# A change to a kernel

A Trainium2 kernel in raw Bass. Each change is traced through the code before it is run; then its result is given, and at the end why.

## The inputs

From the reference program:

~~~python
D_MODEL = 1024
BATCH = 1
SEQ = 512
DEPTH = 1
DEC_BATCH = 8
DEC_SEQ = 8
PAST_LEN = 2048
PAGE_SIZE = 128
N_HEADS = 8
HEAD_DIM = 64
ATT_WIDTH = N_HEADS * HEAD_DIM
IDX_HEADS = 4
IDX_DIM = 64
TOP_K_MAX = 256
Q_BLOCK = 128
ROPE_THETA = 10000.0
POOL_WINDOWS = (2, 4, 8, 16)
POOL_GROUPS = 4
POOL_WIDTH = 512
POOL_GW = POOL_WIDTH // POOL_GROUPS
POOL_STATE = 15
N_EXPERTS = 64
TOP_K_EXPERTS = 8
N_GROUPS = 8
TOPK_GROUPS = 4
EXPERT_DIM = 256
SHARED_DIM = 256
ROUTED_SCALE = 2.5
PLE_DIM = 256
LN_EPS = 1e-5
DN_ALPHA = (2 * DEPTH) ** 0.25
DN_BETA = (8 * DEPTH) ** -0.25
IN_SIZES = (ATT_WIDTH, HEAD_DIM, HEAD_DIM, IDX_HEADS * IDX_DIM, IDX_DIM, IDX_HEADS, POOL_WIDTH, D_MODEL, D_MODEL)
IN_WIDTH = sum(IN_SIZES)
kernel_name = 'dsa_pool_hybrid_moe_step'
~~~

The reference program's inputs, by name, type and shape:

~~~text
x_prompt: float32 [1, 512, 1024]
x_sample: float32 [8, 8, 1024]
cache_k: float32 [1, 160, 128, 64]
cache_v: float32 [1, 160, 128, 64]
cache_kidx: float32 [1, 160, 128, 64]
state_pool: float32 [1, 8, 15, 512]
page_table: int32 [8, 16]
p_prompt: float32 [1, 1, 512, 256]
p_sample: float32 [1, 8, 8, 256]
w_in: float32 [1, 1024, 3524]
w_att_out: float32 [1, 512, 1024]
w_pool_grp: float32 [1, 4, 128, 128]
pool_scale: float32 [1, 512]
w_pool_out: float32 [1, 512, 1024]
w_out: float32 [1, 1024, 1024]
ln1_g: float32 [1, 1024]
ln1_b: float32 [1, 1024]
w_router: float32 [1, 1024, 64]
router_bias: float32 [1, 64]
w_exp13: float32 [1, 64, 1024, 512]
w_exp2: float32 [1, 64, 256, 1024]
w_sh13: float32 [1, 1024, 512]
w_sh2: float32 [1, 256, 1024]
ln2_g: float32 [1, 1024]
ln2_b: float32 [1, 1024]
w_ple_in: float32 [1, 256, 1024]
w_ple_gate: float32 [1, 1024, 1024]
~~~

## The kernel

This version passes the check below. Parts that the changes do not touch are left out, as marked.

~~~python
from contextlib import ExitStack
import concourse.bass as bass
from concourse import mybir
P = 128
D = 1024
KT = D // P
SEQ = 512
DB = 8
DT = 8
NS = DB * DT
NTOK = SEQ + NS
PAST = 2048
# ... lines 13 to 21 left out
NE = 64
TOPE = 8
# ... lines 24 to 45 left out
ROWS = [128, 128, 128, 128, 64]
IN_QUADRANT = [1, 3, 0, 2]
IDX_AT = [32 * IN_QUADRANT.index(i) for i in range(4)]
NT = len(ROWS)
LAST_ORDER = [0, 1, 2, 3, 4]
EARLY = 2
# ... lines 52 to 62 left out
def constants():
# ... lines 64 to 104 left out
    cs, sn = np.cos(ang.astype(np.float64)).astype(np.float32), np.sin(ang.astype(np.float64)).astype(np.float32)
    rot = np.zeros((NT * P, 2, HD), np.float32)
    rot[:NTOK, 0] = np.concatenate([cs, cs], 1)
# ... lines 108 to 114 left out
    add = lambda key, who: jobs.append((key, who))
# ... lines 116 to 221 left out
def build(nc, a, o):
# ... lines 223 to 234 left out
    with ctx:
        def sem(name):
            return ctx.enter_context(nc.semaphore(name))
        KB = 1024
        ARENA = 212800
        arena = ctx.enter_context(nc.sbuf_tensor("arena", [P, ARENA // 4], F32))
        def at(byte, width, rows=P):
            assert byte % 4 == 0 and byte + 4 * width <= ARENA, (byte, width)
            return arena[0:rows, byte // 4:byte // 4 + width]
        C0, SMALL, RING, GATE = 0, 7 * KB, 14 * KB, 46 * KB
        assert NCONST * 4 <= SMALL
        LG = GATE + 40 * KB
        SS = LG + 4 * SK * 4
# ... lines 248 to 250 left out
        QT = XT + 18 * KB
        PV = QT + 18 * KB
# ... lines 253 to 280 left out
        ring = [at(RING + 16 * KB * s, 4096) for s in range(2)]
        xs = at(GATE, NT * D).rearrange("p (t n) -> p t n", t=NT)
        xT = at(XT, KT * NTOK).rearrange("p (k n) -> p k n", k=KT)
        qT = at(QT, H * SEQ).rearrange("p (t h n) -> p t h n", t=4, h=H)
        qbd = at(GATE + 16 * KB, DB * P).rearrange("p (b q) -> p b q", b=DB)
        rowsR = at(PV, 2 * 9 * P).rearrange("p (s h d) -> p s h d", s=2, h=9)
        ropeA = at(PV + 10 * KB, 512)
        ropeB = at(PV + 12 * KB, 512)
# ... lines 289 to 291 left out
        knat = [at(where, NPG * P).rearrange("p (g d) -> p g d", g=NPG)
                for where in (GATE + 20 * KB, GATE + 28 * KB, PV + 14 * KB, PV + 22 * KB)]
        kkT = [at(GATE + 8 * KB * s, PAST) for s in range(2)]
# ... lines 295 to 298 left out
        logit = at(LG, 4 * SK).rearrange("p (c s) -> p c s", c=4)
        uext = at(PV, PG * 528).rearrange("p (g n) -> p g n", g=PG)
        uexs = at(PV + 8448, PG * DB * 23).rearrange("p (g b n) -> p g b n", g=PG, b=DB)
        win = [at(PV + 11392 + 2112 * s, 528) for s in range(2)]
        wins = [at(PV + 15616 + 736 * s, DB * 23).rearrange("p (b n) -> p b n", b=DB) for s in range(2)]
        wgrp = at(PV + 17152, PG * P).rearrange("p (g d) -> p g d", g=PG)
        poolT = at(PV + 19200, PG * NTOK).rearrange("p (g n) -> p g n", g=PG)
        pmt = [at(PV + 28416 + 2048 * s, 512) for s in range(2)]
        ust = at(GATE + 16 * KB, 1024).rearrange("p (s n) -> p s n", s=2)
        stnat = at(GATE + 36 * KB, 512, DB * PST)
        uflat = at(PV + 11392, PG * NS).rearrange("p (g n) -> p g n", g=PG)
        sga = at(PV, NT * D).rearrange("p (t n) -> p t n", t=NT)
        m = at(GATE + 20 * KB, NT * D).rearrange("p (t n) -> p t n", t=NT)
        values = [at(where, NPG * HD).rearrange("p (g d) -> p g d", d=HD)
                  for where in (PV + 20 * KB, PV + 24 * KB, PV + 28 * KB, GATE + 16 * KB, QT, QT + 4 * KB, QT + 8 * KB, QT + 12 * KB)]
        probs = [at(REL + 2 * KB * s, 512) for s in range(3)]
        attnT = at(GATE, 4 * NTOK).rearrange("p (k n) -> p k n", k=4)
        att = at(GATE + 9216, 512)
        probsT = [at(GATE + 11264 + 2 * KB * s, 512) for s in range(2)]
# ... lines 318 to 322 left out
        XR = LG + 48 * KB
        mtmp = [at(XR + 20 * KB + 2 * KB * s, 512) for s in range(2)]
        TILE_AT = {3: 0, 2: 4 * KB, 4: 8 * KB, 0: 10 * KB, 1: 14 * KB}
        mT = [at(GATE + TILE_AT[t], KT * ROWS[t]).rearrange("p (k n) -> p k n", k=KT) for t in range(NT)]
        hT = mT
        xr = at(XR, NT * D).rearrange("p (t n) -> p t n", t=NT)
        lng, lnb = at(PV + 20 * KB, D), at(PV + 24 * KB, D)
        wrout = at(PV + 28 * KB, KT * NE).rearrange("p (k e) -> p k e", k=KT)
        rbias = at(PV + 30 * KB, NE)
        stat6 = at(PV + 30 * KB + 256, 12).rearrange("p (c k) -> p c k", c=2)
        mv = at(PV + 30 * KB + 320, 2 * NT).rearrange("p (t k) -> p t k", t=NT)
        rstd = at(PV + 30 * KB + 384, NT)
        R0 = PV + 8 * KB
# ... lines 336 to 349 left out
        incl = at(R0 + 4208, NE)
        gpart = at(R0 + 4464, NE)
        SHARED_AT = {4: PV + 20 * KB, 0: PV + 21 * KB, 1: GATE + 19 * KB, 2: GATE + 19 * KB, 3: GATE + 19 * KB}
        shsig = [at(SHARED_AT[t], ED) for t in range(NT)]
        shact = shsig
        SHARED_T_AT = {4: RING + 28 * KB, 0: RING + 28 * KB + 512, 1: RING + 29 * KB + 512, 2: RING + 30 * KB + 512, 3: GATE + 18 * KB}
        shaT = [at(SHARED_T_AT[t], 2 * ROWS[t]).rearrange("p (k n) -> p k n", k=2) for t in range(NT)]
        VF = 9
        V8 = at(SMALL, NT * NE * VF // 2).bitcast(BF16).rearrange("p (t e k) -> p t e k", t=NT, e=NE)
        posm = at(RING + 24 * KB + 1280, NT * NE).rearrange("p (t e) -> p t e", t=NT)
        UNROLL = 6
        meta = at(SMALL + 6400, UNROLL * 4).rearrange("p (s k) -> p s k", s=UNROLL)
        metai = meta.bitcast(U32)
        fields = at(SMALL + 6672, 2 * VF).rearrange("p (s k) -> p s k", s=2)
        meta3 = at(SMALL + 6640, 6).rearrange("p (s k) -> p s k", s=2)
        w13 = [at(LG + 16 * KB * s, KT * 512).rearrange("p (k n) -> p k n", k=KT) for s in range(4)]
        w13_rows = [at(LG + 16 * KB * s, KT * 512)for s in range(4)]
        w2_rows = [at(LG + (64 + 8 * s) * KB, 2 * D) for s in range(4)]
        w2 = [at(LG + (64 + 8 * s) * KB, 2 * D).rearrange("p (k n) -> p k n", k=2) for s in range(4)]
        ov_w13, ov_w2 = w13[3], w2[3]
        xg = [at(PV + (8 + 4 * s) * KB, D) for s in range(2)]
        xg_cols = [x.rearrange("p (j k a) -> p k j a", j=4, k=KT) for x in xg]
        hp = xr
        xgT = [at(PV + (16 + 4 * s) * KB, D).rearrange("p (k n) -> p k n", k=KT) for s in range(2)]
        ye = [at(PV + 24 * KB, D), at(GATE + 8 * KB, D)]
        onehot = [at(RING + 24 * KB + 2560 * s, NT * P // 2).bitcast(BF16).rearrange("p (t n) -> p t n", t=NT) for s in range(2)]
        esig = [at(GATE + (12 + s) * KB, ED) for s in range(2)]
        eact = [at(GATE + (14 + s) * KB, ED) for s in range(2)]
        posm2 = at(PV + 29 * KB + 512, NT * NE).rearrange("p (t e) -> p t e", t=NT)
        onehot2 = at(PV + 28 * KB, NT * P // 2).bitcast(BF16).rearrange("p (t n) -> p t n", t=NT)
        eactT = [at(GATE + (16 + s) * KB, 2 * P).rearrange("p (k n) -> p k n", k=2) for s in range(2)]
        esig2, eact2 = at(GATE + 8 * KB, ED), at(GATE + 9 * KB, ED)
        eactT2 = at(GATE + 10 * KB, 2 * P).rearrange("p (k n) -> p k n", k=2)
        regroup = at(SMALL + 5760, P // 2).bitcast(BF16)
        spread_list = [at(SMALL + 6016 + 16 * s, 4).bitcast(BF16).rearrange("p (i j) -> p i j", i=2) for s in range(2)]
        pieces = at(SMALL + 6048, UNROLL * 4).bitcast(U32).rearrange("p (s j) -> p s j", s=UNROLL)
        longest = at(SMALL + 6560, 8, 1)
        blocks_f = at(SMALL + 6592, 8, 1)
        blocks_i = at(SMALL + 6628, 1, 1).bitcast(I32)
        wo1 = at(LG + 72 * KB, KT * 512).rearrange("p (k n) -> p k n", k=KT)
        yu = [at(where, D) for where in [LG + 16 * KB + 4 * KB * i for i in range(4)] + [GATE + 4 * KB, PV + 20 * KB]]
        y_pair = [[at(GATE, D), at(PV + 28 * KB, D)], [at(PV + 16 * KB, D), at(PV + 24 * KB, D)]]
        ylate = [at(LG + 32 * KB, (TOPE - EARLY) * D).rearrange("p (j n) -> p j n", j=TOPE - EARLY)]
        y_place = [[ylate[0][:, j, :] for j in range(TOPE - EARLY)], yu]
        wpin = at(LG, 2 * D).rearrange("p (k n) -> p k n", k=2)
        g2, b2 = at(LG + 56 * KB, D), at(LG + 60 * KB, D)
        h2T = [at(PV + (8 + 4 * s) * KB, D).rearrange("p (k n) -> p k n", k=KT) for s in range(2)]
        pnat = at(LG + 8 * KB, NT * PLE).rearrange("p (t n) -> p t n", t=NT)
        peT = at(LG + 64 * KB, 2 * NTOK).rearrange("p (k n) -> p k n", k=2)
        sg = [at(GATE + 8 * KB + 2 * KB * s, 512) for s in range(4)]
        pin = [at(LG + (72 + 4 * t) * KB, D) for t in range(NT)]
        wpg = at(RING, KT * D).rearrange("p (k n) -> p k n", k=KT)
        stat6b = at(GATE + 17 * KB, 12).rearrange("p (c k) -> p c k", c=2)
        mvb = at(GATE + 17 * KB + 64, 2 * NT).rearrange("p (t k) -> p t k", t=NT)
        rstdb = at(GATE + 17 * KB + 128, NT)
        ps = [ctx.enter_context(nc.psum_tensor(f"ps{i}", [P, 512], F32)) for i in range(8)]
        h_dram = nc.dram_tensor("h_rows", [NTOK, D], F32, kind="Internal").ap()
        h_quarters = h_dram.rearrange("n (q c) -> (n q) c", q=4)
        y_dram = nc.dram_tensor("y_rows", [NTOK * TOPE, D], F32, kind="Internal").ap()
        xp = a["x_prompt"].rearrange("a (t p) n -> p (a t) n", p=P)
        xsm = a["x_sample"].rearrange("b t n -> (b t) n")
        w_in = a["w_in"][0].rearrange("(k p) n -> p k n", p=P)
        out_k_p = o["k_prompt"].rearrange("a b (t p) d -> p (a b t) d", p=P)
        out_v_p = o["v_prompt"].rearrange("a b (t p) d -> p (a b t) d", p=P)
        out_i_p = o["kidx_prompt"].rearrange("a b (t p) d -> p (a b t) d", p=P)
        out_k_s = o["k_sample"].rearrange("a b t d -> (a b t) d")
        out_v_s = o["v_sample"].rearrange("a b t d -> (a b t) d")
        out_i_s = o["kidx_sample"].rearrange("a b t d -> (a b t) d")
        def wide(w, rows, c0, c1):
            return a[w][0].rearrange("(k p) n -> p k n", p=P)[:, :, c0:c1]
        RING_ITEMS = [("wq", w_in[:, :, QC:QC + 512], ("kv", NT - 1)), ("wkv", w_in[:, :, KVC:UC], ("kv", NT - 1)),
                      ("wu", w_in[:, :, UC:GAC], ("u", PG - 1, 1)),
                      ("wgb0", w_in[:, :, GBC:GBC + 512], ("gb", 1, NT - 1)),
                      ("wgb1", w_in[:, :, GBC + 512:GBC + 1024], ("gb", 1, NT - 1)),
                      ("wpo", wide("w_pool_out", 4, 0, D), ("pm", NT - 1, 1)),
                      ("wga0", w_in[:, :, GAC:GAC + 512], ("ga", 1, NT - 1)),
                      ("wga1", w_in[:, :, GAC + 512:GAC + 1024], ("ga", 1, NT - 1)),
                      ("wao", wide("w_att_out", 4, 0, D), ("m1", NT - 1, 1)),
                      ("wo0", wide("w_out", 8, 0, 512), ("wo", 0, MIX_ORDER[-1])),
                      ("sh13", wide("w_sh13", 8, 0, 512), None),
                      ("sh2", wide("w_sh2", 2, 0, D), None)]
# ... lines 431 to 484 left out
        w2_in = [sem(f"down_weights_in{s}") for s in range(4)]
        oh_ready = sem("onehot_ready")
        list_ready = sem("list_ready")
        meta_ready = sem("meta_ready")
        meta_summed = sem("meta_summed")
        fields_ready = sem("own_fields_ready")
        xg_clear = sem("gather_buffers_cleared")
        gathered = [sem("gathered0"), sem("gathered1")]
        turned = sem("gathered_turned")
        spread_ready = sem("list_spread_over_blocks")
        regrouped = sem("list_regrouped")
        ranked = sem("places_in_lists_ready")
        pieces_ready = sem("piece_rows_ready")
        permuted = sem("h_columns_permuted")
        up = sem("up_done")
        sig_ready = sem("sigmoid_ready")
        silu_done = sem("silu_done")
        act_ready = sem("act_ready")
        act_turned = sem("act_turned")
        actT_ready = sem("actT_ready")
        down = sem("down_done")
        ya = sem("y_half_by_scalar")
        yb = sem("y_half_by_vector")
        scattered = [sem("scattered0"), sem("scattered1")]
        passed_dve = sem("vector_passed_a_wait")
        passed_pool = sem("pool_passed_a_wait")
        ov_w = sem("further_weights_in")
        ov_v = sem("further_vector_steps")
        ov_p = sem("further_tensor_steps")
        ov_a = sem("further_scalar_steps")
        ov_g = sem("further_gathered")
        ov_s = sem("further_scattered")
        shifted = sem("further_block_shifted")
        ov_m = sem("further_meta_summed")
        ov_u = sem("further_silu_done")
        ov_done = sem("further_rounds_done")
        ov_back = sem("fourth_experts_weights_back")
# ... lines 522 to 529 stand in the diff
        last_in_ = sem("first_tile_last_choices_in")
        tile_in = [sem(f"choices_of_tile_in{i}") for i in range(NT)]
        fin_in = sem("finish_inputs_in")
        norm2_in = sem("second_norm_weights_in")
        pin_saved = sem("ple_in_saved")
        pe_turned = sem("embeddings_turned")
        pe_read = sem("embeddings_read")
        y_summed = sem("choices_summed")
        var2 = sem("variance2_ready")
        rstd2 = sem("rstd2_ready")
        h2_ready = sem("h2_ready")
        h2_turned = sem("h2_turned")
        h2_read = sem("h2T_ready")
        gate_up = sem("ple_gate_up")
        pin_up = sem("ple_in_up")
        sg_ready = sem("ple_sigmoid_ready")
        mul_done = sem("ple_product_done")
        out_ready = sem("out_ready")
        last_ready = sem("last_tile_ready")
        stored = sem("outputs_stored")
        order = {"pe": [], "act": [], "dve": []}
        def filled(eng, key):
            who, n = number[key]
            eng.wait_ge(bank_filled[who], n)
        def read(eng, key):
            who, n = number[key]
            eng.wait_ge(bank_read[who], n)
        def half(b, t, c):
            return b[64 * c:64 * c + NS] if t == 4 else b[0:ROWS[t]]
        def claim(pe, key):
            order["pe"].append(key)
            if prev[key]:
                read(pe, prev[key])
            return ps[bank_of[key]]
        def take(eng, key):
            order[number[key][0]].append(key)
            filled(eng, key)
# ... lines 567 to 578 left out
        def span(t):
            return slice(P * t, P * t + ROWS[t])
# ... lines 581 to 590 left out
        def firsts(k):
            return [c for c, part in parts_of(k) if part == 0]
        def last_round(e):
            return (PARTS * e + PARTS - 1) // 4
        def choice_landed(eng, j):
            last = last_round(NE - TOPE + j)
            eng.wait_ge(scattered[0], 16 * (last // 2 + 1))
            eng.wait_ge(scattered[1], 16 * ((last + 1) // 2))
        def further(eng, body, before=None, after=None):
# ... lines 600 to 610 left out
        def load_pages(eng, b, parts, done, first=0, last=NPG):
            with eng.Fori(first // 4, last // 4) as g4:
# ... lines 613 to 616 left out
        def load_keys(eng, b, done, first, last):
# ... lines 618 to 620 left out
            load_pages(eng, b, (("cache_kidx", lambda g: knat[s][:, bass.ds(g, 1), 0:IDX][:, 0, :]),
                                ("cache_k", lambda g: knat[s][:, bass.ds(g, 1), IDX:][:, 0, :])), done[s], first, last)
# ... lines 623 to 630 left out
        def _(sp):
# ... lines 632 to 677 left out
            sp.dma_start(wo1, wide("w_out", 8, 512, D)).then_inc(wo1_in, 16)
# ... lines 679 to 693 left out
                load_2(e, 3, ov_w)
            def fourth_back(rounds):
                sp.wait_ge(ov_done, rounds + 1)
                load_13(3, 3, ov_back)
                load_2(3, 3, ov_back)
            further(sp, further_weights, after=fourth_back)
            gate_w = a["w_ple_gate"][0].rearrange("(k p) n -> p k n", p=P)
            def load_four(g):
                sp.wait_ge(up, 3 * g + 1)
                load_13(4 * g + 4, 0)
                if g > 0:
                    sp.wait_ge(down, 6 * g)
                    load_2(4 * g + 2, 2)
                    load_2(4 * g + 3, 3)
                sp.wait_ge(up, 3 * g + 2)
                load_13(4 * g + 5, 1)
                sp.wait_ge(down, 6 * g + 2)
                load_2(4 * g + 4, 0)
                sp.wait_ge(up, 3 * g + 3)
                load_13(4 * g + 6, 2)
                sp.wait_ge(down, 6 * g + 4)
                load_2(4 * g + 5, 1)
                load_13(4 * g + 7, 3)
            load_four(0)
            for g in range(1, NE // 4 - 1):
                load_four(g)
            def load_choice(i, j, dest, done):
                t = LAST_ORDER[i]
                choice_landed(sp, j)
                sp.dma_start(dest[0:ROWS[t]], y_dram[j * NTOK + P * t:j * NTOK + P * t + ROWS[t], :]).then_inc(done, 16)
            def load_choices(i, j0, j1, done):
                t = LAST_ORDER[i]
                choice_landed(sp, j1 - 1)
                if i % 2 == 0:
                    sp.dma_start(ylate[0][0:ROWS[t], j0 - EARLY:j1 - EARLY],
                                 y_dram.rearrange("(j p) n -> p j n", j=TOPE)[P * t:P * t + ROWS[t], j0:j1]).then_inc(done, 16)
# ... lines 730 to 735 stand in the diff
            sp.dma_start(pnat[:, 0:4, :], a["p_prompt"].rearrange("a b (t p) n -> p (a b t) n", p=P)).then_inc(emb_in, 16)
            sp.dma_start(pnat[0:NS, 4, :], a["p_sample"].rearrange("a b t n -> (a b t) n")).then_inc(emb_in, 16)
            sp.wait_ge(down, 2 * (last_round(NE - 5) + 1))
            load_2(NE - 2, 2)
# ... lines 740 to 761 stand in the diff
            for i, t in enumerate(LAST_ORDER):
                if i < NT - 1:
                    sp.wait_ge(out_ready, 2 * i + 2)
                else:
                    sp.wait_ge(last_ready, 2)
                sp.dma_start(yp[:, t, :] if t < 4 else ysm, m[0:ROWS[t], t, :]).then_inc(stored, 16)
            sp.wait_ge(stored, 16 * NT)
            all_rows_stored(sp)
            sp.wait_ge(ust_out, 48)
        @block.gpsimd
        def _(pool):
            count = [0]
            def link(ins):
                count[0] += 1
                ins.then_inc(pstep, 1)
                pool.wait_ge(pstep, count[0])
            pool.dma_start(rotary, a["rotary"].rearrange("(t p) c d -> p t c d", p=P)).then_inc(rotary_in, 16)
            pool.dma_start(pages, a["page_table"].rearrange("b g -> (b g)").unsqueeze(0)).then_inc(pages_in, 16)
            pool.dma_start(pscale, a["pool_scale"][0].rearrange("(g p) -> p g", p=P), allow_slow_non_contiguous=True).then_inc(aux_in, 16)
            for s in range(2):
                ins = nc.gpsimd.memset(rowsR[:, s, 4:8, 0:HD], 0.0)
            ins.then_inc(rows_cleared, 1)
            def some_keys(b):
                load_keys(pool, b, keys_by_pool, 0, POOL_PAGES)
            pool.wait_ge(pages_in, 16)
            some_keys(0)
            some_keys(1)
            for t in range(NT):
                if t == 2:
                    filled(pool, ("xT", NT - 1, 0))
                    filled(pool, ("xT", NT - 1, 1))
                    nc.gpsimd.memset(qbd, 0.0).then_inc(blocks_cleared, 1)
                if t in (2, 4):
                    some_keys(t // 2 + 1)
                pool.wait_ge(roped, t + 1)
                n, s = ROWS[t], t % 2
# ... lines 798 to 865 left out
            last_row, last_choice = pool.to_reg(4 * NTOK - 1), pool.to_reg(NTOK * TOPE - 1)
# ... lines 867 to 875 left out
            def scatter(e, k):
                pool.wait_ge(ya, e + 1)
                pool.wait_ge(yb, e + 1)
                pool.sem_inc(passed_pool, 1)
                pool.indirect_dma_start(out=y_dram, out_offset=bass.IndirectOffsetOnAxis(ap=metai[:, k, 1:2], axis=0),
                                        in_=ye[k % 2], in_offset=None,
                                        bounds_check=last_choice, oob_is_err=False).then_inc(scattered[k % 2], 16)
            def expert(i, k, first=False, last=False):
                if not (last and k >= UNROLL - 3):
                    gather(i + 3, (k + 3) % UNROLL)
                if not (first and k == 0):
                    scatter(i - 1, (k - 1) % UNROLL)
            pool.sem_inc(ov_done, 1)
            def further_rows(n, e):
                pool.wait_ge(ov_v, V_STEPS * n + 4)
                pool.sem_inc(passed_pool, 1)
                for j in range(4):
                    pool.indirect_dma_start(out=xg[0][:, 256 * j:256 * j + 256], out_offset=None, in_=h_quarters,
                                            in_offset=bass.IndirectOffsetOnAxis(ap=pieces[:, 0, j:j + 1], axis=0),
                                            bounds_check=last_row, oob_is_err=False).then_inc(ov_g, 16)
                pool.wait_ge(ov_v, V_STEPS * n + 8)
                pool.sem_inc(passed_pool, 1)
                pool.indirect_dma_start(out=y_dram, out_offset=bass.IndirectOffsetOnAxis(ap=metai[:, 0, 1:2], axis=0),
                                        in_=ye[0], in_offset=None,
                                        bounds_check=last_choice, oob_is_err=False).then_inc(ov_s, 16)
                pool.wait_ge(ov_s, 16 * n + 16)
                pool.sem_inc(ov_done, 1)
            further(pool, further_rows)
            for e in range(3):
                gather(e, e)
            for k in range(UNROLL):
                expert(k, k, first=True)
            for q in range(1, ROUNDS // UNROLL - 1):
                for k in range(UNROLL):
                    expert(UNROLL * q + k, k)
            for k in range(UNROLL):
                expert(ROUNDS - UNROLL + k, k, last=True)
# ... lines 913 to 942 stand in the diff
                return nc.scalar.activation(out, in_, ACT.Copy, scale=scale)
            def turn_in(t):
                b = take(act, ("xT", t, 0))
                frees(copy(xT[:, 0:4, span(t)], b[:, :].rearrange("p (k n) -> p k n", k=4)[:, :, 0:ROWS[t]]), ("xT", t, 0))
                if t > 0:
                    b = take(act, ("xT", t, 1))
                    frees(copy(xT[:, 4:8, span(t)], b[:, :].rearrange("p (k n) -> p k n", k=4)[:, :, 0:ROWS[t]]), ("xT", t, 1))
            def keysT(b):
                for i in range(4):
                    bk = take(act, ("kT", b, i))
                    frees(copy(kkT[b % 2][:, 512 * i:512 * i + 512], bk[:, :]), ("kT", b, i))
            for t in range(3):
                turn_in(t)
            for t in range(NT):
                n = ROWS[t]
                if t + 3 < NT:
                    turn_in(t + 3)
                if t == NT - 1:
                    keysT(0)
                for i in range(2):
                    b = take(act, ("rt", t, i))
                    heads4 = b[:, :].rearrange("p (k n) -> p k n", k=4)[:, :, 0:n]
                    if t < 4:
                        ins = copy(qT[:, t, 4 * i:4 * i + 4, :], heads4)
                    else:
                        if i == 0:
                            act.wait_ge(blocks_cleared, 1)
                        by_b = heads4.rearrange("p h (b t) -> p b h t", b=DB)
                        if i == 0:
                            for b0 in range(4):
                                o1 = IDX_AT[b0]
                                copy(qbd[0:IDX, b0::4, o1:o1 + 32].rearrange("p b (h t) -> p b h t", h=4), by_b[0:IDX, b0::4])
                        for odd in range(2):
                            o1 = 64 * odd + 32 * i
                            ins = copy(qbd[IDX:, odd::2, o1:o1 + 32].rearrange("p b (h t) -> p b h t", h=4), by_b[IDX:, odd::2])
                    frees(ins, ("rt", t, i))
                b = take(act, ("rt", t, 2))
# ... lines 980 to 1134 left out
            def expert(i, k, first=False, last=False):
                act.wait_ge(up, i + 1)
                if not (first and k < 2):
                    act.wait_ge(act_ready, i - 1)
                nc.scalar.activation(esig[k % 2], ps[k % 2][:, 0:ED], ACT.Sigmoid).then_inc(sig_ready, 1)
                if not (first and k == 0):
# ... lines 1141 to 1163 left out
            for k in range(UNROLL):
                expert(k, k, first=True)
# ... lines 1166 to 1180 left out
            def h2_copies(q):
                for i in range(2):
                    act.wait_ge(h2_turned, 2 * q + i + 1)
                    r = ROWS[LAST_ORDER[q]]
                    copy(h2T[q % 2][:, 4 * i:4 * i + 4, 0:r], ps[4 + i][:, :].rearrange("p (k n) -> p k n", k=4)[:, :, 0:r]).then_inc(h2_read, 1)
            h2_copies(0)
            for q, t in enumerate(LAST_ORDER):
                r = ROWS[t]
                for c in range(2):
# ... lines 1190 to 1193 left out
                    if n >= 4:
                        act.wait_ge(out_ready, n - 3)
                    nc.scalar.activation(sg[n % 4][0:r, :], half(ps[n % 4], t, c), ACT.Sigmoid).then_inc(sg_ready, 1)
        @block.tensor
        def _(pe):
# ... lines 1199 to 1496 left out
            def rank(i):
# ... lines 1498 to 1500 left out
                b, cs = ps[6 if i < 3 else 7], slice(NE * i, NE * i + NE)
                for n, u in enumerate(MIX_ORDER[:i]):
                    mm(b[0:r, cs], const("ones", ROWS[u])[:, 0:r], selM[0:ROWS[u], u, :], start=(n == 0), stop=False)
                mm(b[0:r, cs], const("upper", r)[:, 0:r], selM[0:r, t, :], start=(i == 0), stop=True).then_inc(rank_made, 1)
# ... lines 1505 to 1533 left out
            def up_x(q, k):
# ... lines 1535 to 1540 left out
                for kk in range(KT):
                    for n, (c, part) in enumerate(parts_of(k)):
                        w = slice(32 * n, 32 * n + 32)
                        ins = mm(ps[k % 2][w, :], xgT[k % 2][:, kk, w], w13[c % 4][:, kk, :], start=(kk == 0), stop=(kk == KT - 1))
                ins.then_inc(up, 1)
            def down_x(q, k):
# ... lines 1547 to 1553 left out
                for h in range(2):
                    for kk in range(2):
                        for n, (c, part) in enumerate(parts_of(k)):
                            w = slice(32 * n, 32 * n + 32)
# ... lines 1558 to 1566 left out
            def expert(q, k, first=False, last=False):
                i = UNROLL * q + k
                up_x(q, k)
                if first and k == 1:
# ... lines 1571 to 1576 left out
                if not (first and k == 0):
# ... lines 1578 to 1585 left out
                if not (first and k == 0):
# ... lines 1587 to 1651 left out
            for k in range(UNROLL):
                expert(0, k, first=True)
# ... lines 1654 to 1667 left out
                    ins = nc.tensor.transpose(ps[6 + t % 2][:, P * k:P * k + r], pnat[0:r, t, P * k:P * k + P], ident[0:r, 0:r])
                ins.then_inc(pe_turned, 1)
            pe.wait_ge(pe_read, NT)
            for t in range(4):
                r = ROWS[t]
                for c in range(2):
                    n = 2 * t + c
                    if n >= 2:
                        pe.wait_ge(pin_saved, n - 1)
                    for k in range(2):
                        ins = mm(ps[2 + c][0:r, :], peT[:, k, span(t)], wpin[:, k, 512 * c:512 * c + 512], start=(k == 0), stop=(k == 1))
                    ins.then_inc(pin_up, 1)
            pe.wait_ge(pin_saved, 8)
            for ins in two_halves(ps[2:4], lambda k: peT[:, k, span(4)], lambda k, c: wpin[:, k, 512 * c:512 * c + 512], 2):
                ins.then_inc(pin_up, 1)
            pe.wait_ge(pin_saved, 2 * NT)
            def turn_h2(q):
                t = LAST_ORDER[q]
                r = ROWS[t]
                pe.wait_ge(h2_ready, q + 1)
                for i in range(2):
                    if q >= 1:
                        pe.wait_ge(h2_read, 2 * q)
                    for j in range(4):
                        k = 4 * i + j
                        ins = nc.tensor.transpose(ps[4 + i][:, P * j:P * j + r], m[0:r, t, P * k:P * k + P], ident[0:r, 0:r])
                    ins.then_inc(h2_turned, 1)
            turn_h2(0)
            pe.wait_ge(fin_in, 16)
            for q, t in enumerate(LAST_ORDER):
                r = ROWS[t]
                pe.wait_ge(h2_read, 2 * q + 2)
                if t == 4:
                    for ins in two_halves(ps[0:2], lambda k: h2T[q % 2][:, k, 0:NS], lambda k, c: wpg[:, k, 512 * c:512 * c + 512], KT):
                        ins.then_inc(gate_up, 1)
                    continue
                for c in range(2):
# ... lines 1705 to 1710 stand in the diff
                        ins = mm(ps[n % 4][0:r, :], h2T[q % 2][:, k, 0:r], wpg[:, k, 512 * c:512 * c + 512], start=(k == 0), stop=(k == KT - 1))
                    ins.then_inc(gate_up, 1)
        @block.vector
        def _(dve):
            v = nc.vector
            steps = [0]
            def link(ins):
                steps[0] += 1
                ins.then_inc(step, 1)
                dve.wait_ge(step, steps[0])
            def mine(key):
                read(dve, key)
            def turn_in(t):
                b = take(dve, ("xT", t, 1))
                frees(v.tensor_copy(xT[:, 4:8, span(t)], b[:, :].rearrange("p (k n) -> p k n", k=4)[:, :, 0:ROWS[t]]), ("xT", t, 1))
            turn_in(0)
            dve.wait_ge(rotary_in, 16)
            dve.wait_ge(rows_cleared, 1)
            def rotate(r, t, src, nh, a_, b_, out):
                s = src.rearrange("p (h d) -> p h d", h=nh)
                ca = a_.rearrange("p (h d) -> p h d", h=nh)
                cb = b_.rearrange("p (h d) -> p h d", h=nh)
                cos = rotary[0:r, t, 0, :].unsqueeze(1).broadcast_to([r, nh, HD])
                sin = rotary[0:r, t, 1, :].unsqueeze(1).broadcast_to([r, nh, HD])
                v.tensor_tensor(ca, s, cos, ALU.mult)
                v.tensor_tensor(cb[:, :, 0:32], s[:, :, 32:64], sin[:, :, 0:32], ALU.mult)
                return v.tensor_tensor(cb[:, :, 32:64], s[:, :, 0:32], sin[:, :, 32:64], ALU.mult), (ca, cb, out)
            def total(parts):
                ca, cb, out = parts
                return v.tensor_tensor(out, ca, cb, ALU.add)
            for t in range(NT):
                r, s = ROWS[t], t % 2
                if t >= 1:
                    dve.wait_ge(roped, t)
                if t >= 2:
                    filled(dve, ("rt", t - 2, 2))
# ... lines 1747 to 1891 left out
            for n, (t, c) in enumerate([(t, c) for t in range(NT) for c in range(2)]):
# ... lines 1893 to 1895 left out
                cs = slice(512 * c, 512 * c + 512)
                frees(v.tensor_tensor(mtmp[n % 2][0:r, :], half(b, t, c), sga[0:r, t, cs], ALU.mult), key)
                mine(key)
                ins = v.tensor_tensor(m[0:r, t, cs], m[0:r, t, cs], mtmp[n % 2][0:r, :], ALU.add)
# ... lines 1900 to 1976 left out
            for i, t in enumerate(MIX_ORDER):
                r = ROWS[t]
                for c in range(2):
                    key = ("wo", c, t)
                    b = take(dve, key)
                    cs = slice(512 * c, 512 * c + 512)
                    frees(v.scalar_tensor_tensor(out=m[0:r, t, cs], in0=xr[0:r, t, cs], scalar=ALPHA, in1=half(b, t, c),
# ... lines 1984 to 2006 left out
            def slots_of(e, out, places, first, n):
                return v.tensor_tensor(out, const("iota")[:, first:first + n].unsqueeze(1).broadcast_to([P, NT, n]),
# ... lines 2009 to 2032 left out
            def one_hot(q, k):
# ... lines 2034 to 2037 left out
                for c in sorted({c for c, part in parts}):
# ... lines 2039 to 2064 left out
            def shared_part(n):
# ... lines 2066 to 2077 left out
                for c_ in (range(2) if t == 4 else (c,)):
                    cs = slice(512 * c_, 512 * c_ + 512)
                    ins = v.scalar_tensor_tensor(out=m[0:r, t, cs], in0=m[0:r, t, cs], scalar=ALPHA, in1=half(ps[4], t, c_),
# ... lines 2081 to 2124 left out
            def expert(q, k, first=False, last=False):
                i = UNROLL * q + k
                if not (last and k >= UNROLL - 3):
                    make_meta(i + 3, (k + 3) % UNROLL)
                if first and k == 0:
                    turn_x(1, 1)
                dve.wait_ge(sig_ready, i + 1)
                if not (first and k < 2):
                    dve.wait_ge(act_turned, i - 1)
                v.tensor_tensor(esig[k % 2], ps[k % 2][:, 0:ED], esig[k % 2], ALU.mult).then_inc(silu_done, 1)
                dve.wait_ge(silu_done, i + 1)
                v.tensor_tensor(by_pairs(eact[k % 2]), in_pairs(ps[k % 2][:, ED:512]), in_pairs(esig[k % 2]), ALU.mult).then_inc(act_ready, 1)
                if not (last and k >= UNROLL - 5):
                    one_hot(q, k + 5)
                if not (last and k == UNROLL - 1 or first and k == 0):
                    turn_x(i + 1, (k + 1) % UNROLL)
                if not (first and k == 0):
                    y_half(i - 1, (k - 1) % UNROLL)
                if not (last and k >= UNROLL - 3):
                    make_pieces(i + 3, (k + 3) % UNROLL)
                n = part_of_round(i - 1)
                if n is not None:
                    shared_part(n)
                if last and k == UNROLL - 2:
                    add_early(0)
            def add_early(j):
                t = LAST_ORDER[0]
                r = ROWS[t]
                dve.wait_ge(yu_in[j], 16)
                if j >= 1:
                    dve.wait_ge(y_added, j)
                v.tensor_tensor(m[0:r, t, :], m[0:r, t, :], y_pair[0][j][0:r, :], ALU.add).then_inc(y_added, 1)
            for k in range(UNROLL):
                expert(0, k, first=True)
            for q in range(1, ROUNDS // UNROLL - 1):
                for k in range(UNROLL):
                    expert(q, k)
            for k in range(UNROLL):
                expert(ROUNDS // UNROLL - 1, k, last=True)
# ... lines 2164 to 2185 stand in the diff
            def gated(i):
                t = LAST_ORDER[i]
                r = ROWS[t]
                for c in range(2):
                    n = 2 * i + c
                    cs = slice(512 * c, 512 * c + 512)
                    dve.wait_ge(sg_ready, n + 1)
                    v.tensor_tensor(sg[n % 4][0:r, :], pin[t][0:r, cs], sg[n % 4][0:r, :], ALU.mult).then_inc(mul_done, 1)
# ... lines 2194 to 2207 stand in the diff
            got = order[who]
            assert got == want, (who, [x for x in zip(got, want) if x[0] != x[1]][:2], len(got), len(want))
        assert order["pe"] == [key for key, _ in jobs]
_INS = ['x_prompt', 'x_sample', 'cache_k', 'cache_v', 'cache_kidx', 'state_pool', 'page_table', 'p_prompt', 'p_sample',
        'w_in', 'w_att_out', 'w_pool_grp', 'pool_scale', 'w_pool_out', 'w_out', 'ln1_g', 'ln1_b', 'w_router',
        'router_bias', 'w_exp13', 'w_exp2', 'w_sh13', 'w_sh2', 'ln2_g', 'ln2_b', 'w_ple_in', 'w_ple_gate']
_OUTS = [('y_prompt', (1, 512, 1024)), ('y_sample', (8, 8, 1024)), ('k_prompt', (1, 1, 512, 64)),
         ('v_prompt', (1, 1, 512, 64)), ('kidx_prompt', (1, 1, 512, 64)), ('pool_prompt', (1, 1, 15, 512)),
         ('k_sample', (1, 8, 8, 64)), ('v_sample', (1, 8, 8, 64)), ('kidx_sample', (1, 8, 8, 64)),
         ('pool_sample', (1, 8, 15, 512))]
def kernel(**inputs):
    import numpy as _np
    import concourse.bacc as _bacc
    from concourse import mybir as _mybir
    from concourse.bass_utils import run_bass_kernel_spmd as _run
    nc = _bacc.Bacc("TRN2", target_bir_lowering=False, num_devices=1)
    arrays, a, o = {}, {}, {}
    data = {name: _np.ascontiguousarray(inputs[name]) for name in _INS}
    data["consts"], data["rotary"] = constants()
    for name, x in data.items():
        arrays[f"in_{name}"] = x
        a[name] = nc.dram_tensor(f"in_{name}", x.shape, _mybir.dt.from_np(x.dtype), kind="ExternalInput").ap()
    a["n_phys"] = data["cache_k"].shape[1]
    for name, shape in _OUTS:
        o[name] = nc.dram_tensor(f"out_{name}", shape, F32, kind="ExternalOutput").ap()
    build(nc, a, o)
    r = _run(nc, [arrays], core_ids=[0])
    return tuple(r.results[0][f"out_{name}"] for name, _ in _OUTS)
~~~

## The check

Each version is built for the chip and then run in the instruction-level simulator with its race detector on. The run must end, and the outputs must be finite and agree with the reference within bounds. A version can fail by a data race, a semaphore race, a deadlock, NaN or inf, wrong values, a read of memory that it has not written, or a refusal by the build. The simulator fills memory that was never written with NaN and refuses most reads of bytes that still belong to an earlier tile. The race detector takes semaphore waits and drains, with what follows from them, as order. Queue order serves between TensorE's matmuls and transposes, except in the row-tile case below; on another engine it does not order a compute instruction's write after an earlier compute instruction's read, whatever the distance. It also counts as data races, when nothing orders them, two engines on one PSUM bank and 32-partition quadrant, reads included; two matmuls from different row tiles of one tiling mode into one bank and quadrant; and two Pool instructions in which different Q7 cores both read or both write the same 16 partitions, the cores being counted from each operand's start partition. A wait on an engine's compute instruction covers its earlier compute instructions. Most reads of SBUF or PSUM bytes last written under another tensor's name are refused, padding included.

## Change 1, to the kernel above

~~~diff
--- before.py
+++ after.py
@@ -522,8 +522,8 @@
         rank_made = sem("ranks_summed")
         yu_in = [sem(f"early_choice_in{j}") for j in range(EARLY)]
         three_in = [sem(f"first_three_choices_of_tile_in{i}") for i in range(NT)]
-        three_summed = sem("first_three_choices_summed")
         emb_in = sem("embeddings_in")
+        gate_late_in = sem("second_half_of_gate_weights_in")
         y_added = sem("early_choices_added")
         first_in = sem("first_tile_choices_two_to_four_in")
         fifth_in = sem("first_tile_choice_five_in")
@@ -730,6 +730,10 @@
                 else:
                     for j in range(j0, j1):
                         sp.dma_start(yu[j - EARLY][0:ROWS[t]], y_dram[j * NTOK + P * t:j * NTOK + P * t + ROWS[t], :]).then_inc(done, 16)
+            def load_three(i):
+                for j in range(EARLY):
+                    load_choice(i, j, y_pair[i % 2][j], three_in[i])
+                load_choices(i, EARLY, EARLY + 1, three_in[i])
             load_choice(0, 0, y_pair[0][0], yu_in[0])
             sp.wait_ge(up, last_round(NE - 4) + 1)
             sp.dma_start(wpin, a["w_ple_in"][0].rearrange("(k p) n -> p k n", p=P)).then_inc(emb_in, 16)
@@ -740,22 +744,20 @@
             load_2(NE - 1, 3)
             sp.wait_ge(sh_done, 1)
             sp.wait_ge(list_ready, ROUNDS)
-            sp.dma_start(wpg, gate_w).then_inc(fin_in, 16)
+            sp.dma_start(wpg[:, :, 0:512], gate_w[:, :, 0:512]).then_inc(fin_in, 16)
             load_choice(0, 1, y_pair[0][1], yu_in[1])
             sp.wait_ge(up, ROUNDS)
             load_choices(0, 2, 5, first_in)
             sp.dma_start(g2, a["ln2_g"].partition_broadcast(P)).then_inc(norm2_in, 16)
             sp.dma_start(b2, a["ln2_b"].partition_broadcast(P)).then_inc(norm2_in, 16)
+            load_three(1)
             load_choices(0, 5, 6, fifth_in)
             load_choices(0, 6, 8, last_in_)
-            for i in range(1, NT):
-                if i == 2:
-                    sp.wait_ge(y_added, EARLY)
-                if i >= 2:
-                    sp.wait_ge(y_summed, i - 1)
-                for j in range(EARLY):
-                    load_choice(i, j, y_pair[i % 2][j], three_in[i])
-                load_choices(i, 2, 3, three_in[i])
+            load_choices(1, 3, 8, tile_in[1])
+            sp.dma_start(wpg[:, :, 512:1024], gate_w[:, :, 512:1024]).then_inc(gate_late_in, 16)
+            for i in range(2, NT):
+                sp.wait_ge(y_summed, i - 1)
+                load_three(i)
                 load_choices(i, 3, 8, tile_in[i])
             yp = o["y_prompt"].rearrange("a (t p) n -> p (a t) n", p=P)
             ysm = o["y_sample"].rearrange("b t n -> (b t) n")
@@ -913,30 +915,10 @@
             scatter(ROUNDS - 1, UNROLL - 1)
             for s in range(2):
                 pool.wait_ge(scattered[s], 16 * ROUNDS // 2)
-            def add_gated(i):
-                t = LAST_ORDER[i]
-                r = ROWS[t]
-                for c in range(2):
-                    n = 2 * i + c
-                    cs = slice(512 * c, 512 * c + 512)
-                    pool.wait_ge(mul_done, n + 1)
-                    nc.gpsimd.tensor_tensor(m[0:r, t, cs], m[0:r, t, cs], sg[n % 4][0:r, :], ALU.add).then_inc(out_ready, 1)
-            def sum_three(i):
-                r = ROWS[LAST_ORDER[i]]
-                first, second = y_pair[i % 2]
-                pool.wait_ge(three_in[i], 48)
-                link(nc.gpsimd.tensor_tensor(first[0:r], first[0:r], second[0:r], ALU.add))
-                nc.gpsimd.tensor_tensor(first[0:r], first[0:r], y_place[i % 2][0][0:r], ALU.add).then_inc(three_summed, 1)
             for i, t in enumerate(LAST_ORDER):
                 r = ROWS[t]
                 pool.wait_ge(var2, i + 1)
                 nc.gpsimd.tensor_tensor(rstdb[0:r, t:t + 1], mvb[0:r, t, 1:2], const("mhalf", r), ALU.pow).then_inc(rstd2, 1)
-                pool.wait_ge(h2_ready, i + 1)
-                if i + 1 < NT:
-                    sum_three(i + 1)
-                if i >= 2:
-                    add_gated(i - 2)
-            add_gated(NT - 2)
         @block.scalar
         def _(act):
             def copy(out, in_, scale=1.0):
@@ -1705,6 +1687,8 @@
                     n = 2 * q + c
                     if n >= 4:
                         pe.wait_ge(sg_ready, n - 3)
+                    if q == 0 and c == 1:
+                        pe.wait_ge(gate_late_in, 16)
                     for k in range(KT):
                         if c == 1 and k == KT // 2 and q + 1 < NT:
                             turn_h2(q + 1)
@@ -2164,22 +2148,32 @@
             y_half(ROUNDS - 1, UNROLL - 1)
             add_early(1)
             dve.wait_ge(y_added, EARLY)
+            def sum_three(i):
+                t = LAST_ORDER[i]
+                r = ROWS[t]
+                dve.wait_ge(three_in[i], 48)
+                for part in y_pair[i % 2] + [y_place[i % 2][0]]:
+                    link(v.tensor_tensor(m[0:r, t, :], m[0:r, t, :], part[0:r], ALU.add))
             def choices(i):
                 t = LAST_ORDER[i]
                 r = ROWS[t]
                 if i == 0:
                     for j in range(EARLY, TOPE):
+                        if j == 5:
+                            sum_three(1)
                         if j in (2, 5, 6):
                             dve.wait_ge({2: first_in, 5: fifth_in, 6: last_in_}[j], 16)
                         ins = v.tensor_tensor(m[0:r, t, :], m[0:r, t, :], y_place[0][j - EARLY][0:r], ALU.add)
                         if j < TOPE - 1:
                             link(ins)
                 else:
+                    if i >= 2:
+                        sum_three(i)
                     dve.wait_ge(tile_in[i], 16 if i % 2 == 0 else 16 * (TOPE - EARLY - 1))
                     for j in range(EARLY + 1, TOPE):
-                        link(v.tensor_tensor(m[0:r, t, :], m[0:r, t, :], y_place[i % 2][j - EARLY][0:r], ALU.add))
-                    dve.wait_ge(three_summed, i)
-                    ins = v.tensor_tensor(m[0:r, t, :], m[0:r, t, :], y_pair[i % 2][0][0:r], ALU.add)
+                        ins = v.tensor_tensor(m[0:r, t, :], m[0:r, t, :], y_place[i % 2][j - EARLY][0:r], ALU.add)
+                        if j < TOPE - 1:
+                            link(ins)
                 ins.then_inc(y_summed, 1)
                 dve.wait_ge(y_summed, i + 1)
                 norm_stats(t, stat6b, mvb, var2)
@@ -2194,14 +2188,25 @@
                     if i == NT - 1:
                         dve.wait_ge(mul_done, n + 1)
                         v.tensor_tensor(m[0:r, t, cs], m[0:r, t, cs], sg[n % 4][0:r, :], ALU.add).then_inc(last_ready, 1)
+            def add_gated(i):
+                t = LAST_ORDER[i]
+                r = ROWS[t]
+                for c in range(2):
+                    n = 2 * i + c
+                    cs = slice(512 * c, 512 * c + 512)
+                    dve.wait_ge(mul_done, n + 1)
+                    v.tensor_tensor(m[0:r, t, cs], m[0:r, t, cs], sg[n % 4][0:r, :], ALU.add).then_inc(out_ready, 1)
             choices(0)
             dve.wait_ge(norm2_in, 32)
             for i in range(NT):
                 norm_apply(LAST_ORDER[i], mvb, rstdb, rstd2, g2, b2, h2_ready, i)
+                if i >= 2:
+                    add_gated(i - 2)
                 if i + 1 < NT:
                     choices(i + 1)
                 if i >= 1:
                     gated(i - 1)
+            add_gated(NT - 2)
             gated(NT - 1)
         for who in ("act", "dve"):
             want = [key for key, w_ in jobs if w_ == who]
~~~

### Trace

1. Hunks in diff order.
 - Semaphores: `three_summed` goes, `gate_late_in` comes.
 - SP: `load_three(i)` fills both `y_pair[i % 2]` buffers and choice 2 on `three_in[i]`.
 - SP: `wpg` is loaded in two column halves, on `fin_in` and `gate_late_in`. `load_three(1)` moves ahead of choices 5 to 7 of tile 0, and `load_choices(1, 3, 8, ...)` precedes the late gate half. The loop starts at 2, and `wait_ge(y_added, EARLY)` goes.
 - Pool: `add_gated`, `sum_three` and the `h2_ready` wait go.
 - PE: one wait on `gate_late_in` at q=0, c=1.
 - DVE: `sum_three` adds straight into `m`; the `choices` order changes.
 - DVE: `add_gated` arrives, at i-2 and at the end.

2. Semaphore counts. One is dropped and one added, so the number held is unchanged. `three_in[i]` receives 16 from each of choices 0 and 1 and 16 from choice 2. For i odd, `range(2, 3)` is one DMA; for i even, one block DMA. The total is 48, matching `wait_ge(three_in[i], 48)`. `tile_in[1]` gets 5 x 16 = 80 = 16 * (8 - 2 - 1). That count closes.

3. Gate halves. `wpg = at(RING, KT * D)` takes 32 KiB from RING, and both loads write interleaved columns of it. The first keeps its old waits `sh_done` and `list_ready`; the second is issued later on the same sequencer, hence after them. PE at q=0 reads columns 0:512 for c=0 after `fin_in`, then waits on `gate_late_in` before c=1. Later q follow on PE. For q=0, `LAST_ORDER[0]` is tile 0, not the `two_halves` tile 4, so the wait is met before any second-half read.

4. Can that wait deadlock? SP issues the late half after `choice_landed(7)` only, plus `load_choices(1, 3, 8)`, neither of which needs PE's finish phase. `turn_h2(1)` inside c=1 needs `h2_ready` 2, from `norm_apply` of tile 1, which needs `choices(1)`, `tile_in[1]`, and Pool's `rstd2` after `var2`. None waits for gate matmuls: in DVE order `gated(0)` stands after `choices(1)` and before `norm_apply(1)`. `gated(0)` needs `sg_ready` 2, that is, both gate results of q=0. The c=1 matmuls call `turn_h2(1)` at k=4, which waits `h2_ready` 2, so the loop's order matters here.

5. Correction to step 4 by running the DVE loop: i=0 is norm 0, choices 1, with no gated since i >= 1 fails. i=1 is norm 1, choices 2, gated(0). Thus norm 1 precedes `gated(0)`, and `h2_ready` 2 arrives without it. i=2 is norm 2, add_gated(0), choices 3, gated(1). No cycle there.

6. Reuse of `sg`. ACT at n=4 waits `out_ready >= 1`, given by `add_gated(0)` at i=2; `gated(2)` comes at i=3. At n=8 it waits 5, from `add_gated(2)` at i=4, before `gated(4)`. `gated(3)` at i=4 needs n=6,7, whose waits are `out_ready` 3 and 4, from `add_gated(1)` at i=3. After the loop `add_gated(3)` precedes `gated(4)`. Each add waits `mul_done >= n + 1`, so the product is complete before it is read. SP's stores wait `out_ready >= 2 * i + 2`, which `add_gated` gives for tiles 0 to 3. Closed.

7. `m` on DVE. `sum_three(1)` runs inside `choices(0)` at j=5, into tile 1 of `m`. Every add goes through `link`, which waits for its own step. In `choices(1)` the chain continues with `link` and its last add raises `y_summed`. For i >= 2, `sum_three(i)` runs first. The removed wait `y_added` before tile 2's loads of `y_pair[0]` is replaced by `y_summed >= 1`, which DVE raises after `dve.wait_ge(y_added, EARLY)`. Tile 3's loads of `y_pair[1]` wait `y_summed >= 2`, after `sum_three(1)`. Closed.

8. Destinations of the moved `load_three(1)`. `y_pair[1]` is `at(PV + 16 * KB, D)` and `at(PV + 24 * KB, D)`; choice 2 goes to `yu[0]` at LG + 16 KB. Former users are `xgT[0]` at PV + 16 KB, `ye[0] = at(PV + 24 * KB, D)`, and `w13[1]` at LG + 16 KB. `sp.wait_ge(up, ROUNDS)` covers up-matmul reads of `xgT` and `w13`. Does anything cover the last use of `ye[0]`?

9. Numbers. `load_four` uses 3 rounds for four experts, so a round has four parts and PARTS is 3; ROUNDS = 64 * 3 / 4 = 48, a multiple of UNROLL 6. `last_round(e)` = (3e + 2) // 4. For j=4, e=60: 182 // 4 = 45. For j=5, e=61: 46. For j=7, e=63: 47. For j=0,1,2: 42, 43, 44.

10. Before `load_three(1)` the strongest landing wait is in `load_choices(0, 2, 5, first_in)`: `choice_landed(4)`, asking `scattered[0]` for 16 * (45 // 2 + 1) = 368, rounds 0 to 44 even, and `scattered[1]` for 16 * 23 = 368, rounds 1 to 45 odd. Round 46 is even, k=4, and uses `ye[4 % 2]` = `ye[0]`. It is not covered. The waits in `load_three(1)` itself are for j = 0, 1 and 2, weaker still. The `g2` and `b2` loads have no wait.

11. Does `up >= 48` imply round 46's outputs? DVE's `expert(q, k)` for i=47 first waits `sig_ready >= 48`, which ACT raises after `up >= 48`, and only later calls `y_half(46, 4)`. Thus DVE's half of `ye[0]` is written after `up` reaches 48. Pool then runs `scatter(46, 4)`, reading `in_=ye[0]` after `ya` and `yb` of 47. Nothing makes SP wait for either.

12. So `load_choice(1, 1, y_pair[1][1], three_in[1])` writes PV + 24 KB to 28 KB, rows 0:128, concurrently with `y_half(46)` and the scatter's read. The former order put tile 1's loads behind `load_choices(0, 6, 8)`, whose `choice_landed(7)` asks 384 on both semaphores, rounds 0 to 47; `choice_landed(5)` alone would have asked 384 on `scattered[0]`. The new position precedes both. The Trainium skill page on DMA states that ordering comes from the completion semaphore, and no such wait stands between these accesses.

13. Remaining destinations. `load_choices(1, 3, 8)` writes `yu[1]` to `yu[5]`, LG + 20 to 32 KB, GATE + 4 KB and PV + 20 KB, after choice 7 landed. `load_three(i)` for i >= 2 waits `y_summed`. These hold.

14. Weighing: gate halves, `sg` reuse and DVE chains close. The unordered write over `ye[0]` needs no rare schedule, since `y_half(46)` follows `up` 48 in every run and SP has no wait on it. Wrong values might follow from the overwrite, but the race detector should report the access pair first. The forecast is a data race.

Verdict before the run: it fails with a data race (chance of passing: 4 in 100).

### Result

The version failed with a data race.

~~~text
RaceCondition: Single-core race (core 0)
WRITE(arena) without proper synchronization with prior op READ(arena) that updates scattered0 to 384, but this WRITE only waited on scattered0 >= 368. Both are SDMA packets (numbered per (queue, engine) ring, over the whole run, in the order their producers registered them): prior is packets on SWDGE queue 0 (qPoolDynamic) engines 0,1,2,3,4,5,6,7,8,9,10,11,12,13,14,15 (#459 on engine 0); current is packets on HWDGE queue of SP (qSPDynamicHW) engines 0,1,2,3,4,5,6,7,8,9,10,11,12,13,14,15 (#360 on engine 0): different DMA queues, and nothing but a waited semaphore orders packets across queues. R [cut]
Prior Instruction I-4731 :  PL DMACopy out=[dt.float32@y_rows_set:[[1024, 4608], [1, 1024]]] in=[dt.float32@arena_set+50992:[[53200, 128], [1, 1024]], dt.uint32@arena_set+3409:[[53200, 128], [1, 1]], R[Pool_val_4607_4154]] queue=qPoolDynamic mode=Copy oob_is_err=False cce_op=AluOpType.bypass single_packet=False ant_dge_precooked=False  update:S[scattered0]+=16
Current Instruction I-2153 :  SP DMACopy wait:S[scattered1]>=352 out=[dt.float32@arena_set+50992:[[53200, 128], [1, 1024]]] in=[dt.float32@y_rows_set+720896:[[1024, 128], [1, 1024]]] queue=qSPDynamicHW mode=Copy oob_is_err=True cce_op=AluOpType.bypass single_packet=False ant_dge_precooked=True  update:S[first_three_choices_of_tile_in1]+=16
~~~

## Trying a fix

Steps 8 to 12 found it: the READ is the scatter of round 46 from `ye[0]`, which raises `scattered0` to 384; the WRITE into `y_pair[1][1]` waited only for 368. The repair tried here supplies 384, which `choice_landed(5)` in `load_choices(0, 5, 6, fifth_in)` already asks.

~~~diff
--- before.py
+++ after.py
@@ -751,6 +751,6 @@
             sp.dma_start(g2, a["ln2_g"].partition_broadcast(P)).then_inc(norm2_in, 16)
             sp.dma_start(b2, a["ln2_b"].partition_broadcast(P)).then_inc(norm2_in, 16)
+            load_choices(0, 5, 6, fifth_in)
             load_three(1)
-            load_choices(0, 5, 6, fifth_in)
             load_choices(0, 6, 8, last_in_)
             load_choices(1, 3, 8, tile_in[1])
~~~

With the swap, SP passes `scattered[0]` >= 384 before it writes over `ye[0]`, so round 46's scatter and the half writes before it are ordered. `xgT[0]` and `w13[1]` stay behind `up` 48. DVE waits for `three_in[1]` before `fifth_in`, but SP issues both without needing DVE in between, so no cycle arises, and no count changes. The remaining risk is a second race in left-out lines, in the new DVE sums or the late gate half. Chance of passing: 88 in 100.

The patched version passed the check.

The pass confirms that the 384 asked for choice 5 of tile 0 is enough for `ye[0]`; the patched version was not run on a chip. The patch cures the fault. It gives up the head start over choice 5 alone; `load_three(1)` still precedes choices 6 and 7. Choices 0 and 2 of tile 1 are delayed too, though `up` covers their buffers: a wait for the 384 placed just before choice 1 would spare choice 0, and choice 2 as well only if its load were issued before that wait. No run tested this.

## Why change 1 failed

The deciding rule is in the message: only a waited semaphore orders packets across queues; the Trainium skill's DMA page agrees. Before the change, `choice_landed(7)` inside `load_choices(0, 6, 8, last_in_)` stood in front of tile 1's loads. A chip could be harmed: the load can replace the expert rows before the scatter reads them, or a late half-write can spoil the loaded choice.

The trace in hindsight. The forecast before the run was right; steps 8 to 12 decided it, and they hold. Step 4 set out a wrong DVE order, and step 5 withdrew it within the trace. Step 9 inferred PARTS = 3 and ROUNDS = 48 from `load_four`; step 11 used a `y_half` whose body is left out. The message's counts fit that inference. The patched version leaves the gate halves, the `sg` reuse and the DVE sums untouched, so the check accepts them as they stand.

To carry over. When a DMA load is moved ahead of a later wait, recount for each destination byte which wait covers its last reader and writer; a count on the matmuls that begin a round does not cover the scatter that ends it.
